# A change to a kernel

A Trainium2 kernel in Tile. Each change is traced through the code before it is run; then its result is given, and at the end why.

## The inputs

From the reference program:

~~~python
D_MODEL = 1024
BATCH = 1
SEQ = 512
DEPTH = 2
CHUNK = 64
N_META = 16
N_A_LAYERS = DEPTH // 2
N_B_LAYERS = DEPTH - N_A_LAYERS
D_RNN = 3 * D_MODEL // 2
N_LRU_BLOCKS = 16
LRU_BLOCK = D_RNN // N_LRU_BLOCKS
LRU_C = 8.0
CONV_A_WIDTH = 4
N_FOX_HEADS = 16
FOX_HEAD_DIM = D_MODEL // N_FOX_HEADS
Q_BLOCK = 128
D_FF = ((8 * D_MODEL // 3 + 255) // 256) * 256
CONV_F_WIDTH = 3
DN_ALPHA = (2 * DEPTH) ** 0.25
DN_BETA = (8 * DEPTH) ** -0.25
LN_EPS = 1e-5
kernel_name = "yoco_rglru_fox_convffn_deepnorm"
_drawn_inputs = setup_inputs
def setup_inputs(seed: int = 0) -> dict:
    key = jax.random.key(seed)
    ks = jax.random.split(key, 24)
    f32 = jnp.float32
    d = D_MODEL
    def nrm(k, shape, scale):
        return jax.random.normal(k, shape, f32) * scale
    u = jax.random.uniform(ks[9], (N_A_LAYERS, D_RNN), f32, 0.9, 0.999)
    a0 = u ** (1.0 / LRU_C)
    lam = jnp.log(a0) - jnp.log1p(-a0)
    kv_w = jnp.concatenate([
        nrm(ks[11], (d, d), d ** -0.5),
        nrm(ks[12], (d, d), d ** -0.5 * DN_BETA),
        nrm(ks[13], (d, N_FOX_HEADS), d ** -0.5),
    ], axis=1)
    return {
        "x": nrm(ks[0], (BATCH, SEQ, d), 1.0),
        "meta": nrm(ks[1], (N_META, d), 1.0),
        "a_w_in": nrm(ks[2], (N_A_LAYERS, d, 2 * D_RNN), d ** -0.5),
        "a_conv_w": nrm(ks[3], (N_A_LAYERS, CONV_A_WIDTH, D_RNN), CONV_A_WIDTH ** -0.5),
        "a_conv_b": nrm(ks[4], (N_A_LAYERS, D_RNN), 0.02),
        "a_w_r": nrm(ks[5], (N_A_LAYERS, N_LRU_BLOCKS, LRU_BLOCK, LRU_BLOCK), LRU_BLOCK ** -0.5),
        "a_b_r": nrm(ks[6], (N_A_LAYERS, D_RNN), 0.02),
        "a_w_i": nrm(ks[7], (N_A_LAYERS, N_LRU_BLOCKS, LRU_BLOCK, LRU_BLOCK), LRU_BLOCK ** -0.5),
        "a_b_i": nrm(ks[8], (N_A_LAYERS, D_RNN), 0.02),
        "a_lambda": lam,
        "a_w_out": nrm(ks[10], (N_A_LAYERS, D_RNN, d), D_RNN ** -0.5 * DN_BETA),
        "kv_w": kv_w,
        "kv_f_b": jax.random.uniform(ks[14], (N_FOX_HEADS,), f32, 1.0, 4.0),
        "b_w_in": nrm(ks[15], (N_B_LAYERS, d, 2 * d), d ** -0.5),
        "b_w_out": nrm(ks[16], (N_B_LAYERS, d, d), d ** -0.5 * DN_BETA),
        "f_w_in": nrm(ks[17], (DEPTH, d, 2 * D_FF), d ** -0.5),
        "f_conv_w": nrm(ks[18], (DEPTH, CONV_F_WIDTH, 2 * D_FF), CONV_F_WIDTH ** -0.5),
        "f_conv_b": nrm(ks[19], (DEPTH, 2 * D_FF), 0.02),
        "f_w_out": nrm(ks[20], (DEPTH, D_FF, d), D_FF ** -0.5 * DN_BETA),
        "ln1_g": 1.0 + nrm(ks[21], (DEPTH, d), 0.02),
        "ln1_b": nrm(ks[22], (DEPTH, d), 0.02),
        "ln2_g": 1.0 + nrm(ks[23], (DEPTH, d), 0.02),
        "ln2_b": nrm(jax.random.fold_in(key, 99), (DEPTH, d), 0.02),
    }
def setup_inputs(seed=0):
    import zlib
    import numpy as np
    out = dict(_drawn_inputs(seed))
    spreads = {}
    factors = {'a_b_r': 64.0,
     'a_b_i': 58.895,
     'kv_f_b': 166.704,
     'f_conv_b': 6.282,
     'kv_w': 3.006,
     'b_w_in': 4.486,
     'b_w_out': 3.584}
    for name, (base, spread) in spreads.items():
        noise = np.random.default_rng([zlib.crc32(name.encode()), seed]).standard_normal(out[name].shape)
        drawn = base * np.exp(spread * noise) if base else spread * noise
        out[name] = __import__('jax').numpy.asarray(drawn.astype(out[name].dtype))
    for name, factor in factors.items():
        out[name] = (out[name] * factor).astype(out[name].dtype)
    return out
~~~

## The kernel

This version passes the check below. Parts that the changes do not touch are left out, as marked.

~~~python
import math
from contextlib import ExitStack
import concourse.bass as bass
import concourse.tile as tile
from concourse import mybir
from concourse._compat import with_exitstack
F32 = mybir.dt.float32
F32R = mybir.dt.float32r
AF = mybir.ActivationFunctionType
ALU = mybir.AluOpType
AX = mybir.AxisListType
D, SEQ, META = 1024, 512, 16
T = SEQ + META
RNN, FF, HEADS, HD = 1536, 2816, 16, 64
KD, KR, KF = D // 128, RNN // 128, FF // 128
ALPHA = 4.0 ** 0.25
EPS = 1e-5
PAD = 4
SLOT = PAD + T
NG, NL = 45, 3
AHEAD, EARLY, URGENT = 50, 200, 200
BEFORE = "g0 g0 g1 g1"
SUMMED = "p1 p1"
STARTED = "p1 p1 v1"
PLAN = [
    "v1 v1 v1", "v1 p2 p2 p2", "p2 g2 g2", "p3 p3 p3 p3", "g3 g3 g4", "p4 p4 p4 p4", "v2 v2 v2 v2", "v2 g4 p5 p5",
    "p5 p5 g5 g5", "p6 p6 p6 p6", "v3 v3 v3 v3", "v3 p7 p7 p7", "p7 g6 g6 g7", "g7 e e e", "e e e e", "e e e"]
LRU_W = 960
LRU_AT = {"00": 0, "11": 128, "22": 256, "2": 384, "1": 416, "mid": 544, "12": 672, "10": 704, "mid lo": 832}
P_ACW, P_ACB, P_BR, P_BI, P_LAM = 0, 48, 60, 72, 84
P_FC = 96
P_LN = P_FC + 2 * 4 * 44
NPRM = P_LN + 2 * 4 * 8
class Slot:
    def __init__(self, ap):
        self.f, self.r = ap.bitcast(F32), ap.bitcast(F32R)
class Memory:
    def __init__(self, pool, n, name):
        self.pool, self.idle, self.count, self.name = pool, list(range(n)), 0, name
    def take(self, dtype):
        p = Place()
        p.owner, p.i = self, self.idle.pop(0)
        self.count += 1
        p.ap = self.pool.tile([128, 2 * SLOT], dtype, tag=f"{self.name}{p.i}", bufs=1, name=f"{self.name}_{self.count}")
        p.slots = [Slot(p.ap[:, :SLOT]), Slot(p.ap[:, SLOT:])]
        return p
class Place:
    def __getitem__(self, j):
        return self.slots[j]
    def free(self):
        self.owner.idle.append(self.i)
@with_exitstack
def trunk(ctx: ExitStack, tc: tile.TileContext, d, out):
    nc = tc.nc
    const = ctx.enter_context(tc.tile_pool(name="const", bufs=1))
    psum = ctx.enter_context(tc.tile_pool(name="psum", bufs=1, space=bass.MemoryType.PSUM))
    mem, loads = Memory(const, NG, "g"), Memory(const, NL, "l")
    turn, reserved = [0], set()
    def fresh_bank(i):
        return psum.tile([128, 512], F32, tag=f"b{i}", bufs=1, name="bank")
    def bank():
        while turn[0] % 8 in reserved:
            turn[0] += 1
        turn[0] += 1
        return fresh_bank((turn[0] - 1) % 8)
    prm = const.tile([128, NPRM], F32, name="prm")
    cst = const.tile([128, 272], F32, name="cst")
    small = const.tile([128, 176], F32, name="small")
    ones = const.tile([128, 128], F32, name="ones")
    fb = const.tile([128, HEADS], F32, name="fb")
    ident, tri = cst[:, 0:128], cst[:, 128:256]
    eps = small[:, 36:37]
    def col(i):
        return prm[:, i:i + 1]
    line, late = [None], [None]
    def kept(x, engine):
        if line[0]:
            tc.stamp_issue_order_token(x.ins, line[0] + engine)
        return x
    def tt(eng, o, a, b, op):
        return kept(eng.tensor_tensor(o, a, b, op=op), "v" if eng is nc.vector else "p")
    def stt(o, a, s, b, op0, op1):
        return kept(nc.vector.scalar_tensor_tensor(o, in0=a, scalar=s, in1=b, op0=op0, op1=op1), "v")
    def act(o, i, f, order=None, **k):
        x = nc.scalar.activation(o, i, f, **k)
        if order:
            tc.stamp_issue_order_token(x.ins, order)
            return x
        return kept(x, "a")
    def in_line(f):
        def run(*a, **k):
            line[0] = "norm"
            x = f(*a, **k)
            line[0] = None
            return x
        return run
    class Weights:
        def __init__(self, ap, per=8, width=128):
            self.ap, self.per, self.width = ap, per, width
            self.live = {}
        def get(self, i):
            n = i // self.per
            if n not in self.live:
                w = self.per * self.width
                raw, hi, lo = loads.take(F32), mem.take(F32R), mem.take(F32R)
                with tc.high_priority(EARLY):
                    nc.sync.dma_start(raw.ap[:, :w], self.ap[n])
                with tc.high_priority(AHEAD):
                    line[0] = late[0]
                    kept(nc.scalar.copy(hi.ap[:, :w], raw.ap[:, :w]), "a")
                    tt(nc.vector, lo.ap[:, :w], raw.ap[:, :w], hi.ap[:, :w].bitcast(F32), ALU.subtract)
                    line[0] = None
                raw.free()
# ... lines 114 to 117 left out
        def ahead(self, n):
            for i in range(n):
                self.get(i * self.per)
        def drop(self, upto):
            for n in sorted(self.live):
                if (n + 1) * self.per <= upto:
                    for p in self.live.pop(n):
                        p.free()
    def mm(ps, w, x, first, last):
        nc.tensor.matmul(ps, lhsT=w, rhs=x, start=first, stop=last)
    def turned(ps, x):
        nc.tensor.transpose(ps, x, ident[:x.shape[0], :x.shape[0]])
    def project(ps, W, base, xs, cols, n=None, k0=0, between={}):
        n = n or len(xs)
        for k, x in enumerate(xs, k0):
            if k in between:
                between[k]()
            wh, wl = W.get(base + k)
            xh, xl = x[0].r[:, cols], x[1].r[:, cols]
            mm(ps, wh, xh, k == 0, False)
            mm(ps, wh, xl, False, False)
            mm(ps, wl, xh, False, k == n - 1)
    def project_all(units, xs, between={}):
        n = len(xs)
        for k, x in enumerate(xs):
            if k in between:
                between[k]()
            for ps, W, base, cols in units:
                project(ps, W, base, [x], cols, n, k)
    def split(p, src, cols, rows=slice(0, 128), func=AF.Copy, **k):
        act(p[0].r[rows, cols], src, AF.Copy)
        tt(nc.vector, p[1].r[rows, cols], src, p[0].f[rows, cols], ALU.subtract)
    def split_half(p, src, cols):
        act(p[0].r[:, cols], src, AF.Copy, scale=0.5)
        stt(p[1].r[:, cols], src, 0.5, p[0].f[:, cols], ALU.mult, ALU.subtract)
    def tok(a, n):
        return slice(PAD + a, PAD + a + n)
    A = slice(PAD, SLOT)
    nc.vector.memset(ones, 1.0 / D)
    nc.vector.memset(eps, EPS)
    act(small[:, 37:38], eps, AF.Sigmoid)
    warm = fresh_bank(7)
    for _ in range(11):
        nc.tensor.matmul(warm[:, 0:128], lhsT=ones, rhs=ones, start=True, stop=True)
    xs, x32 = [], [mem.take(F32) for _ in range(KD // 2)]
    W_rec0, W_rec = Weights(d["w_rec0"], per=3), Weights(d["w_rec"])
    for k in range(KD):
        p = mem.take(F32R)
        for s in (p[0], p[1]):
            nc.gpsimd.memset(s.f[:, :PAD], 0.0)
        xs.append(p)
    for k in range(KD):
# ... lines 170 to 177 left out
    def log1p_series(o, e, t1, t2):
        nc.vector.tensor_scalar(t1, e, 2.0, None, op0=ALU.add)
        nc.vector.reciprocal(t2, t1)
        tt(nc.vector, t1, e, t2, ALU.mult)
        tt(nc.vector, t2, t1, t1, ALU.mult)
        nc.vector.tensor_scalar(o, t2, 1.0 / 15.0, None, op0=ALU.mult)
        for n in (13, 11, 9, 7, 5, 3):
            stt(o, o, 1.0 / n, t2, ALU.add, ALU.mult)
        stt(o, o, 1.0, t1, ALU.add, ALU.mult)
        nc.vector.tensor_scalar(o, o, 2.0, None, op0=ALU.mult)
    m8, p4 = small[:, 0:12], small[:, 12:24]
    def decay_rates():
        lam = prm[:, P_LAM:P_LAM + KR]
        w0, w1, w2, w3 = (small[:, 40 + 12 * i:52 + 12 * i] for i in range(4))
        act(w0, lam, AF.Abs)
        act(w0, w0, AF.Exp, scale=-1.0)
        log1p_series(w3, w0, w1, w2)
        nc.vector.tensor_scalar(w1, lam, -1.0, 0.0, op0=ALU.mult, op1=ALU.max)
        tt(nc.vector, w1, w1, w3, ALU.add)
        nc.vector.tensor_scalar(m8, w1, -8.0, None, op0=ALU.mult)
        nc.vector.tensor_scalar(p4, w1, 4.0, None, op0=ALU.mult)
        nc.sync.dma_start(cst, d["cst"])
        nc.sync.dma_start(fb, d["fb"])
    class Norm:
        def __init__(self, old, old32, halves, layer, which, tail, keep=True, last=False):
            self.old, self.old32, self.halves, self.tail, self.keep, self.last = old, old32, halves, tail, keep, last
            self.base = P_LN + (layer * 4 + which * 2) * 8
            self.rp, self.banks = None, {}
        def r(self, m, c):
            return self.rp[m // 2][m % 2].f[:, c]
        def add(self, m, h, ps, first, final):
            t0, n = self.halves[h]
            c = tok(t0, n)
            if self.rp is None:
                self.rp = self.old32 or [mem.take(F32) for _ in range(KD // 2)]
            r = self.r(m, c)
            early = KD - self.tail
            if final and m >= early:
                in_line(self.late)(m, h, c, ps[:, :n])
                return
            if first and self.old32:
                stt(r, self.old32[m // 2][m % 2].f[:, c], ALPHA, ps[:, :n], ALU.mult, ALU.add)
            elif first:
                hi, lo = self.old[m].slots
                stt(r, lo.f[:, c], ALPHA, ps[:, :n], ALU.mult, ALU.add)
                stt(r, hi.f[:, c], ALPHA, r, ALU.mult, ALU.add)
            else:
                tt(nc.vector, r, r, ps[:, :n], ALU.add)
            if not final:
                return
            if m == 0 and h == 0:
                self.S, self.Q, self.X = mem.take(F32), mem.take(F32), mem.take(F32)
            S, s = self.S[0].f[:, c], self.S[1].f[:, c]
            if m == 1:
                tt(nc.gpsimd, S, self.r(0, c), r, ALU.add)
            elif 1 < m < early:
                tt(nc.vector if m == early - 1 else nc.gpsimd, S, S, r, ALU.add)
        def sum(self, m, h, ps):
            t0, n = self.halves[h]
            r = self.r(m, tok(t0, n))
            tt(nc.vector, r, r, ps[:, :n], ALU.add)
        def late(self, m, h, c, ps):
            r, S = self.r(m, c), self.S[0].f[:, c]
            tt(nc.vector, r, r, ps, ALU.add)
            tt(nc.vector, S, S, r, ALU.add)
            self.square(m, h, c)
        @in_line
        def center(self, h, first):
            t0, n = self.halves[h]
            c = tok(t0, n)
            early = KD - self.tail
            S, s = self.S[0].f[:, c], self.S[1].f[:, c]
            mean = bank()[:, :n]
            mm(mean, ones, S, True, True)
            act(s, mean, AF.Copy, scale=KD / early)
            stt(S, s, -float(early), S, ALU.mult, ALU.add)
            for k in range(early):
                tt(nc.vector, self.r(k, c), self.r(k, c), s, ALU.subtract)
                self.square(k, h, c)
            for k in range(early, KD):
                r = self.r(k, c)
                if not first:
                    tt(nc.vector, r, r, s, ALU.subtract)
                elif self.old32:
                    stt(r, self.old32[k // 2][k % 2].f[:, c], ALPHA, s, ALU.mult, ALU.subtract)
                else:
                    hi, lo = self.old[k].slots
                    stt(r, lo.f[:, c], ALPHA, s, ALU.mult, ALU.subtract)
                    stt(r, hi.f[:, c], ALPHA, r, ALU.mult, ALU.add)
            act(small[:, 38:39], self.X[1].f[:, c.start:c.start + 1], AF.Sqrt)
        def square(self, m, h, c):
            r, q = self.r(m, c), self.Q[0].f[:, c]
            e = nc.vector if m >= KD - self.tail else nc.gpsimd
            if m == 0:
                act(q, r, AF.Square)
            else:
                x = (self.X[0], self.X[1], self.Q[1])[m % 3].f[:, c]
                act(x, r, AF.Square)
                tt(e, q, q, x, ALU.add)
        def its_bank(self, i, h):
            if self.last or h == 0:
                b = bank()
                self.banks[i] = (turn[0] - 1) % 8
                return b
            return fresh_bank(self.banks[i])
        def sums(self, h, parts, first, last):
            c = tok(*self.halves[h])
            if first:
                self.sum_banks = [self.its_bank(i, h)[:, :self.halves[h][1]] for i in range(2)]
            for ps, x in zip(self.sum_banks, parts):
                mm(ps, ones, x.f[:, c], first, last)
        @in_line
        def measure(self, h, parts=None):
            c = tok(*self.halves[h])
            self.sums(h, parts or (self.S[0], self.Q[0]), not parts, True)
            self.shift, q = self.sum_banks
            v, w = self.Q[0].f[:, c], self.X[0].f[:, c]
            act(w, self.shift, AF.Square)
            act(self.S[1].f[:, c], self.shift, AF.Copy)
            pass
            tt(nc.vector, v, q, w, ALU.subtract)
            act(v, v, AF.Sqrt, bias=eps)
        open = None
        def spread(self, h, new):
            chunk = in_line(self.chunk)
            yield in_line(self.begin)(h)
            for m in range(KD):
                yield chunk(h, m, new)
            yield in_line(self.lows)()
        def begin(self, h):
            v = self.Q[0].f[:, tok(*self.halves[h])]
            pass
            kept(nc.vector.reciprocal(v, v), "v")
            self.shifted(h, range(KD))
        def shifted(self, h, ms):
            t0, n = self.halves[h]
            c = tok(t0, n)
            for m in ms:
                r = self.r(m, c)
                if m < (4 if self.last else 3):
                    tt(nc.vector, r, r, self.shift, ALU.subtract)
                else:
                    tt(nc.gpsimd, r, r, self.S[1].f[:, c], ALU.subtract)
        def chunk(self, h, m, new):
            t0, n = self.halves[h]
            c = tok(t0, n)
            r = self.r(m, c)
            g, b = col(self.base + m), col(self.base + 8 + m)
            stt(r, r, g, self.Q[0].f[:, c], ALU.mult, ALU.mult)
            if self.last:
                act(r, r, AF.Identity, bias=b)
                o = slice(t0 - META, t0 - META + n)
                if h == 1 and m >= 6:
                    nc.sync.dma_start(out[m][:, o], r)
                elif m % 2:
                    pair = self.rp[m // 2].ap.rearrange("p (s x) -> p s x", s=2)
                    nc.sync.dma_start(out[m - 1:m + 1].rearrange("s p x -> p s x")[:, :, o], pair[:, :, c])
                return
            p = new[m]
            act(p[0].r[:, c], r, AF.Identity, bias=b)
            self.lows()
            self.open = p[1].r[:, c], r, b, p[0].f[:, c], ALU.add, ALU.subtract
        def lows(self):
            if self.open:
                stt(*self.open)
            self.open = None
        def residual(self):
            for h, (t0, n) in enumerate(self.halves):
                for m in range(KD):
                    r = self.r(m, tok(t0, n))
                    nc.gpsimd.tensor_scalar(r, r, 1.0, col(self.base + 8 + m), op0=ALU.mult, op1=ALU.add)
        def fresh(self):
            new = []
            for m in range(KD):
                p = mem.take(F32R)
                for s in p.slots:
                    nc.gpsimd.memset(s.f[:, :PAD], 0.0)
                new.append(p)
            return new
        def close(self):
            keep = self.keep
            if keep:
                self.residual()
            for p in ([] if keep else self.rp) + [self.S, self.Q, self.X]:
                p.free()
            return self.rp if keep else None
    def out_products(W, base, ins, norm, m, h, held={}, between={}, get=bank):
        K = len(ins)
        t0, n = norm.halves[h]
        if (m, h) in held:
            ps, k, b = held[m, h]
            reserved.remove(b)
        else:
            ps, k = get(), 0
        project(ps[:, :n], W, base + m * K, ins[k:], tok(t0, n), K, k, between)
        if h == 1:
            W.drop(base + (m + 1) * K)
        return ps
    def out_unit(W, base, ins, norm, m, h, first, final, held={}, between={}, get=bank):
        norm.add(m, h, out_products(W, base, ins, norm, m, h, held, between, get), first, final)
    def out_hold(W, base, ins, K, norm, m, h):
        t0, w = norm.halves[h]
        ps = bank()
        reserved.add((turn[0] - 1) % 8)
        project(ps[:, :w], W, base + m * K, ins, tok(t0, w), K)
        return ps, len(ins), (turn[0] - 1) % 8
    def out_last(W, base, ins, norm, first, following, held={}, tail=None):
        cut = KD - norm.tail
        for m in range(cut):
            for h in range(2):
                out_unit(W, base, ins, norm, m, h, first and not tail, True, held)
        for V, n in following:
            V.ahead(n)
        norm.center(0, first)
        W, base, ins = tail or (W, base, ins)
        K = len(ins)
        for m in range(cut, KD):
            with tc.high_priority(URGENT):
                out_unit(W, base, ins, norm, m, 0, first, True, held)
            if m == cut:
                norm.center(1, first)
        norm.new = new = norm.fresh()
        norm.steps = [norm.spread(i, new) for i in range(2)]
        def step(n):
            for _ in range(n):
                next(norm.steps[0])
        hooks = {cut: {K-1: lambda: norm.measure(0)}, cut + 1: {3: lambda: step(1), K - 1: lambda: step(2)}}
        for m in range(cut, KD):
            with tc.high_priority(URGENT):
                out_unit(W, base, ins, norm, m, 1, first, True, {}, hooks.get(m, {}))
                if m > cut and m < KD - 1:
                    step(1)
        for p in ins + (norm.old if first and not norm.old32 else []):
            p.free()
        return new
    def out_end(W, base, ins, norm, held):
        cut = KD - norm.tail
        norm.steps = [norm.spread(i, None) for i in range(2)]
        def step(n):
            for _ in range(n):
                next(norm.steps[0], None)
        for h in range(2):
            for m in range(KD):
                with tc.high_priority(URGENT):
                    between = {}
                    if h and m == KD - 1:
                        between[len(ins) - 1] = lambda: norm.sums(1, (norm.S[0], norm.Q[0]), True, False)
                    ps = out_products(W, base, ins, norm, m, h, held, between)
                    if m == cut:
                        norm.center(h, False)
                    if h and m == KD - 1:
                        in_line(norm.sum)(m, h, ps)
                    else:
                        norm.add(m, h, ps, False, True)
                    if h:
                        if m == 0:
# ... lines 434 to 437 left out
        with tc.high_priority(URGENT):
            t0, n = norm.halves[1]
            c = tok(t0, n)
            x = norm.X[(KD - 1) % 3] if (KD - 1) % 3 < 2 else norm.Q[1]
            in_line(act)(x.f[:, c], norm.r(KD - 1, c), AF.Square)
            norm.measure(1, (norm.rp[(KD - 1) // 2][(KD - 1) % 2], x))
            for _ in norm.steps[1]:
                pass
    def rest(norm):
        first, second = norm.steps
        def before(k):
            late[0] = 'norm'
            with tc.high_priority(URGENT):
                for _ in range(3 if k == 0 else 1):
                    next(first, None)
                if k == 1:
                    norm.measure(1)
                if k >= 5:
                    for _ in range(3 if k < KD - 1 else KD + 1):
                        next(second, None)
        return {k: lambda k=k: before(k) for k in range(KD)}
    HALVES = [(0, 272), (272, 256)]
    NEED = [(14, 258), (272, 256)]
    used = {}
    def gbank(first, n):
        used[first] = used.get(first, -1) + 1
        return fresh_bank(first + used[first] % n)
    W_lru, W_gate = Weights(d["w_lru"], per=1, width=LRU_W), Weights(d["w_gate"])
    xc, ax, stacks = [], [], {}
    def stack(g):
        x0, x1, x2 = xc[3 * g:3 * g + 3]
        p, e = mem.take(F32R), mem.take(F32R)
        first, second, ends = p[0], p[1], e[0]
        f0, f1, f2 = (ax[3 * g + i][1].f for i in range(3))
        stacks[g] = p, e
        def high(o, to, x, of):
            nc.gpsimd.tensor_scalar(o.r[to, A], x[of, A], 1.0, 0.0, op0=ALU.mult, op1=ALU.add)
        def low(o, to, p, x, of):
            tt(nc.vector, o.r[to, A], x[of, A], p[0].f[of, A], ALU.subtract)
        r = [slice(32 * i, 32 * i + 32) for i in range(4)]
        top, bottom = slice(0, 64), slice(64, 128)
# ... lines 479 to 486 left out
    def recurrent_in(g):
        first = {}
        if g == 0:
            for k in range(KD):
                for m in range(3):
                    for t0, n in HALVES:
                        if k == 0:
                            first[m, t0] = fresh_bank(len(first))
                        project(first[m, t0][:, :n + 4], W_rec0, 3 * k + m - k, xs[k:k + 1], slice(t0, t0 + n + 4), KD, k)
            W_rec0.drop(3 * KD)
        for m in range(3 * g, 3 * g + 3):
# ... lines 498 to 500 left out
            for t0, n in HALVES:
                if g == 0:
                    ps = first[m, t0]
                else:
                    ps = gbank(0, 4)
                    project(ps[:, :n + 4], W_rec, (m - 3) * KD, xs, slice(t0, t0 + n + 4))
                c = tok(t0, n)
                act(x.f[:, c], ps[:, 4:n + 4], AF.Identity, scale=col(P_ACW + 36 + m), bias=col(P_ACB + m))
                for j in (2, 1, 0):
                    stt(x.f[:, c], ps[:, j + 1:j + 1 + n], col(P_ACW + 12 * j + m), x.f[:, c], ALU.mult, ALU.add)
                split(p, x.f[:, c], c)
            W_rec.drop((m - 2) * KD)
            xc.append(p)
            ax.append(q)
    def lru(g):
        gates = []
        for mc in range(3):
            m = 3 * g + mc
            ri = mem.take(F32)
            for gate, bias in ((0, P_BR), (1, P_BI)):
                wh, wl = W_lru.get(2 * g + gate)
                p, e = stacks[g]
                x, x1 = xc[3 * g + mc], xc[3 * g + 1]
                parts = {0: [(wh, "1", p[0]), (wl, "10", x1[0])], 1: [(wh, "mid", e[0]), (wl, "mid lo", e[0])],
                         2: [(wh, "2", p[1]), (wl, "12", x1[0])]}[mc]
                parts = [(wh, str(11 * mc).zfill(2), x[0]), (wh, str(11 * mc).zfill(2), x[1]), (wl, str(11 * mc).zfill(2), x[0])] + parts
                for t0, n in HALVES:
                    ps = gbank(4, 4)
                    c = tok(t0, n)
                    for i, (w, name, y) in enumerate(parts):
                        o = LRU_AT[name]
                        mm(ps[:, :n], w[:, o:o + 128], y.r[:, c], i == 0, i == len(parts) - 1)
                    act(ri[gate].f[:, c], ps[:, :n], AF.Sigmoid, bias=col(bias + m), order="lru")
            gates.append(ri)
        W_lru.drop(2 * g + 2)
# ... lines 536 to 542 left out
        for mc in range(3):
            r = gates[mc][0].f[:, A]
            act(r, r, AF.Sqrt, order="lru")
        for mc in range(3):
            m = 3 * g + mc
            r, i = (s.f[:, A] for s in gates[mc].slots)
            a, x = (s.f[:, A] for s in ax[m].slots)
            stt(r, a, 1.0, r, ALU.add, ALU.mult)
            tt(nc.gpsimd, i, i, x, ALU.mult)
            tt(nc.vector, r, r, i, ALU.mult)
# ... lines 553 to 556 left out
    def gate_project(m):
        q = ax[m]
        for t0, n in HALVES:
            ps = gbank(0, 4)
            c = tok(t0, n)
            project(ps[:, :n], W_gate, m * KD, xs, c)
            if m < KR - 3:
                nc.vector.tensor_copy(q[0].f[:, c], ps[:, :n])
            else:
                act(q[0].f[:, c], ps[:, :n], AF.Gelu_apprx_tanh, order="lru")
        W_gate.drop((m + 1) * KD)
    def gate_finish(m):
        q, p = ax[m], mem.take(F32R)
        if m < KR - 3:
            act(q[0].f[:, A], q[0].f[:, A], AF.Gelu_apprx_tanh, order="lru")
        tt(nc.vector, q[1].f[:, A], q[0].f[:, A], q[1].f[:, A], ALU.mult)
        split(p, q[1].f[:, A], A)
        q.free()
        ps_in.append(p)
# ... lines 576 to 598 left out
    held = {(0, i): out_hold(W_aout, 0, ps_in[:-1], KR, norm, 0, i) for i in range(2)}
    h = out_last(W_aout, 0, ps_in, norm, True, [(W_fin[0], 4)], held)
    def conv_ffn(layer, before, halves, norm, following):
        h, h32 = before.new, before.rp
        norm.old32 = h32
        W, V = W_fin[layer], Weights(d[f"w_fout{layer}"])
        base = P_FC + layer * 4 * 44
        cols = slice(PAD + halves[0][0], PAD + halves[1][0] + halves[1][1])
        gs, ts = [], {}
        def conv(m, v, half, ps):
            t0, n = halves[half]
            i = base + 22 * v + m
            x = ts[m][v].f[:, tok(t0, n)]
            act(x, ps[:, 2:n + 2], AF.Identity, scale=col(i + 88), bias=col(i + 132))
            stt(x, ps[:, 1:n + 1], col(i + 44), x, ALU.mult, ALU.add)
            stt(x, ps[:, 0:n], col(i), x, ALU.mult, ALU.add)
            if half == 1:
                W.drop((2 * m + v + 1) * KD)
        def part(m, v, half):
            t0, n = halves[half]
            ps = bank()
            return ps[:, :n + 2], W, (2 * m + v) * KD, slice(PAD + t0 - 2, PAD + t0 + n)
        def first_chunks():
            mv = [(m, v) for m in range(2) for v in range(2)]
            for half in range(2):
                units = [part(m, v, half) for m, v in mv]
                project_all(units, h, {} if half else rest(before))
                if half == 0:
                    for m in range(2):
                        ts[m] = mem.take(F32)
                for (m, v), u in zip(mv, units):
                    conv(m, v, half, u[0])
            before.close()
        def gated(m):
            t = ts[m]
            a, b = t[0].f[:, cols], t[1].f[:, cols]
            act(a, a, AF.Gelu_apprx_tanh)
            tt(nc.vector, b, a, b, ALU.mult)
            p = mem.take(F32R)
            split(p, b, cols)
            t.free()
            gs.append(p)
# ... lines 641 to 644 left out
        for m in range(2, KF):
# ... lines 646 to 653 left out
            if m == half_way:
                for k in range(KD):
                    for half in range(2):
                        out_unit(V, 0, gs, norm, k, half, True, False)
                for p in gs:
                    p.free()
                gs = []
            gated(m)
        for p in h:
            p.free()
        if norm.last:
            held = {(i, 0): out_hold(V, KD * half_way, gs[:-1], half_way, norm, i, 0) for i in range(2)}
            return out_end(V, KD * half_way, gs, norm, held)
        held = {(0, i): out_hold(V, KD * half_way, gs[:-1], half_way, norm, 0, i) for i in range(2)}
# ... lines 668 to 670 left out
    after = Norm(None, None, HALVES, 0, 1, 2, keep=False)
    h = conv_ffn(0, norm, HALVES, after, [(W_v0, 4), (W_k, 1), (W_q, 1)])
    R = slice(0, HEADS)
# ... lines 674 to 681 left out
    def forget():
        act(e, z, AF.Abs)
        act(e, e, AF.Exp, scale=-1.0)
        log1p_series(lg, e, t1, t2)
        stt(z, z, 0.0, lg, ALU.min, ALU.subtract)
        hi, lo = lf.ap[:, 0:80], lf.ap[:, 80:160]
        act(hi, z, AF.Copy)
        tt(nc.vector, lo, z, hi.bitcast(F32), ALU.subtract)
    def forget_sums():
        for t0, n in HALVES:
            c = tok(t0, n)
            ps = gbank(6, 2)[:HEADS, :n]
            blocks = [(b, a, w) for b, (a, w) in enumerate(VT) if a < t0 + n]
            for b, a, w in blocks:
                x = max(a, t0)
                u = min(x - a, SEQ - (t0 + n - x))
                for j in range(2):
                    i = 80 * j + HEADS * b
                    mm(ps[:, x - t0:], lf.ap[:w, i:i + HEADS], upto[:w, u:u + t0 + n - x], b == j == 0, j == 1 and b == blocks[-1][0])
            C = [cs[0].r[32 * i:32 * i + HEADS, c] for i in range(4)]
            act(C[0], ps, AF.Copy)
            tt(nc.vector, C[1], ps, cs[0].f[R, c], ALU.subtract)
            act(C[2], ps, AF.Copy, scale=-1.0)
            tt(nc.vector, C[3], cs[0].f[R, c], ps, ALU.subtract)
        lf.free()
        zf.free()
    sg, sg0 = [], const.tile([128, 8, 2], F32, name="sg0")
    def gate_unit(m, half, ps=None):
        t0, n = NEED[half]
        if m % 2 == 0 and half == 0:
            sg.append(mem.take(F32))
        c = tok(t0, n)
        if ps is None:
            ps = gbank(0, 2)
# ... lines 716 to 718 left out
        if half == 0:
            nc.gpsimd.tensor_copy(sg0[:, m, :], o[:, tok(14, 2)])
        else:
            W_g.drop((m + 1) * KD)
    W_v = Weights(d["w_v"], per=4, width=256)
    VT = [(0, 16)] + [(16 + 128 * i, 128) for i in range(4)]
    V = {}
    def value_weights(quarter, k):
        return W_v.get((quarter - 1) * KD + k) if quarter else W_v0.get(k)
    def value_part(quarter, ti, ps, k):
        n = VT[ti][1]
        c = tok(*VT[ti])
        wh, wl = value_weights(quarter, k)
        if ti:
            xh, xl = h[k][0].r[:, c], h[k][1].r[:, c]
            mm(ps, xh, wh, k == 0, False)
            mm(ps, xl, wh, False, False)
            mm(ps, xh, wl, False, k == KD - 1)
            return
        if k:
            mm(ps[:n], xm[:, 48 * k:48 * k + n], wl, False, False)
        mm(ps, xm[:, 48 * k:48 * k + 48], wh, k == 0, k == KD - 1)
        if not k:
            mm(ps[:n], xm[:, 48 * k:48 * k + n], wl, False, False)
    def value_place(quarter, ti, ps):
        w = 256 if quarter else 256 + HEADS
        return ps[:VT[ti][1] if ti else 48, :w]
    def value_done(quarter, ti, ps):
# ... lines 747 to 752 left out
        if ti == 0:
# ... lines 754 to 756 left out
            x = room.ap[:META, :ps.shape[1]]
            act(x, ps[32:48], AF.Copy)
            tt(nc.vector, x, x, ps[:n], ALU.add)
            ps = x
            act(v[0].r[0:16, o], x[:, :256], AF.Copy)
            act(v[0].r[32:48, o], x[:, :256], AF.Copy)
            tt(nc.vector, v[0].r[64:80, o], x[:, :256], v[0].f[0:16, o], ALU.subtract)
        else:
            split(v, ps[:, :256], o)
# ... lines 766 to 774 left out
    def value_unit(quarter, ti):
        ps = value_place(quarter, ti, gbank(0, 2))
        for k in range(KD):
            value_part(quarter, ti, ps, k)
        value_done(quarter, ti, ps)
    nc.gpsimd.memset(xm.bitcast(F32), 0.0)
    QB, KB = [[mem.take(F32R) for _ in range(2)] for _ in range(2)]
    PM, MP = mem.take(F32R), mem.take(F32R)
    top, bottom = own = [slice(0, 64), slice(64, 128)]
    for p in QB + KB:
        for hp, s in enumerate(p.slots):
            if hp:
                nc.gpsimd.memset(s.f[top, :T], 0.0)
# ... lines 788 to 793 left out
    def pair_unit(j, which, half, ps=None):
# ... lines 795 to 798 left out
        t0, n = (NEED if which else HALVES)[half]
        W = W_q if which else W_k
        if ps is None:
            ps = gbank(0, 2)
            project(ps[:, :n], W, j * KD, h, tok(t0, n))
        c = slice(t0, t0 + n)
        a, lo = pairs[j][which], pairs[j][2][which]
        hi = a[1]
        act(hi.r[:, c], ps[:, :n], AF.Copy, scale=0.125 if which else 1.0)
        if which:
            stt(lo.r[:, c], ps[:, :n], 0.125, hi.f[:, c], ALU.mult, ALU.subtract)
        else:
            tt(nc.vector, lo.r[:, c], ps[:, :n], hi.f[:, c], ALU.subtract)
        if half == 0:
            return
# ... lines 814 to 823 left out
    def pair_start(j):
        bias_rows(j)
        pair_unit(j, 0, 0)
    def bias_rows(j):
        for hp in range(2):
            r, o = 2 * j + hp, 64 - 64 * hp
            nc.sync.dma_start(QB[j % 2][hp].f[o + 2:o + 4, :T], cs[0].f[r:r + 33:32, A])
            nc.sync.dma_start(KB[j % 2][hp].f[o:o + 2, :T], cs[0].f[64 + r:97 + r:32, A])
    m0 = const.tile([2, HEADS, META], F32, name="m0")
    st0 = const.tile([2, 3, HEADS], F32, name="st0")
    heads = {}
    def scores(i):
        j, hp = i // 2, i % 2
        ka, qa, kb, qb = pairs[j][0], pairs[j][1], KB[j % 2], QB[j % 2]
        XY = mem.take(F32)
        Z = heads[i - 1][2] if hp else mem.take(F32)
        X, Y, Z0 = XY[0], XY[1], Z[hp]
        P = [None, X.f[:, 0:144], X.f[:, 144:416], Y.f[:, 0:400], Z0.f[:, 0:528]]
        heads[i] = (P, XY, Z)
        bk = [gbank(2, 3) for _ in range(3)]
        place = {(4, 0): (bk[0], 0), (4, 1): (bk[1], 0), (3, 0): (bk[2], 0), (2, 0): (bk[0], 240), (1, 0): (bk[1], 288), (0, 0): (bk[2], 400)}
        st = small[:, 96 + 24 * hp:96 + 24 * hp + 24]
        for ti, (t0, n) in ((4, VT[4]), (3, VT[3]), (2, VT[2]), (1, VT[1]), (0, (14, 2))):
            nk = t0 + n
            parts = [(0, nk)] if nk <= 512 else [(0, 240), (240, 288)]
            q1, q2 = qa[hp].r[:, t0:t0 + n], qb[hp].r[rows[hp], t0:t0 + n]
            sc = []
            for x, (k0, kn) in enumerate(parts):
                pb, c0 = place[ti, x]
                ps = pb[:n, c0:c0 + kn]
                ks = slice(k0, k0 + kn)
                mm(ps, q1, ka[hp].r[:, ks], True, False)
                mm(ps, q2, kb[hp].r[rows[hp], ks], False, True)
                if ti and k0 + kn == nk:
                    dg = ps[:, kn - n:kn]
                    tt(nc.vector, dg, dg, tri[:n, :n], ALU.add)
                sc.append((ps, ks))
            if ti == 0:
                act(m0[:, i, :], sc[0][0], AF.Copy)
                break
            mx, sm, rc = st[:n, ti:ti + 1], st[:n, 8 + ti:9 + ti], st[:n, 16 + ti:17 + ti]
            mx2, sm2 = st[:n, 5:6], st[:n, 13:14]
            nc.vector.tensor_reduce(mx, sc[0][0], axis=AX.X, op=ALU.max, negate=True)
            if len(sc) > 1:
                nc.vector.tensor_reduce(mx2, sc[1][0], axis=AX.X, op=ALU.max, negate=True)
                tt(nc.vector, mx, mx, mx2, ALU.min)
            act(P[ti][:, sc[0][1]], sc[0][0], AF.Exp, bias=mx, accum_out=sm)
            if len(sc) > 1:
                act(P[ti][:, sc[1][1]], sc[1][0], AF.Exp, bias=mx, accum_out=sm2)
                tt(nc.vector, sm, sm, sm2, ALU.add)
            nc.vector.reciprocal(rc, sm)
            (nc.vector if ti < 2 else nc.gpsimd).tensor_scalar(P[ti], P[ti], rc, 0.0, op0=ALU.mult, op1=ALU.add)
            if ti > 2:
# ... lines 877 to 881 left out
    def weigh_early(i):
        P = heads[i][0]
# ... lines 884 to 895 left out
    def weigh_meta(i):
        P, pm = heads[i][0], PM[i % 2]
        bm = gbank(5, 3)
        for ti in range(1, 5):
            turned(bm[0:16, (ti - 1) * 128:ti * 128], P[ti][:, 0:16])
        act(pm.r[0:16, 0:512], bm[0:16, :], AF.Copy)
        act(pm.r[64:80, 0:512], bm[0:16, :], AF.Copy)
        tt(nc.vector, pm.r[32:48, 0:512], bm[0:16, :], pm.f[0:16, 0:512], ALU.subtract)
    def weigh_late(i):
        P, E3 = heads[i][0], heads[i][5][i % 2]
        b3 = gbank(5, 3)
        for ti in range(3, 5):
            turned(b3[:, (ti - 3) * 128:(ti - 2) * 128], P[ti][:, 272:400])
        act(E3.r[:, 0:256], b3[:, :256], AF.Copy)
        tt(nc.vector, E3.r[:, 256:512], b3[:, :256], E3.f[:, 0:256], ALU.subtract)
        heads[i][1].free()
        if i % 2:
            heads[i][2].free()
    og = []
    def mix(i):
# ... lines 916 to 921 left out
        for ti, ph, pl in ((1, E1[0].r[:, 0:512], E1[1].r[:, 0:512]), (2, E2[0].r[:, 0:384], E2[1].r[:, 0:384]),
                           (4, E2[0].r[:, 384:512], E2[1].r[:, 384:512]), (3, e3[:, 0:256], e3[:, 256:512])):
            vh, vl = (s.r[:, vc] for s in V[ti, ch].slots)
            ot = o[:, (ti - 1) * 128:]
            mm(ot[:, :ph.shape[1]], vh, ph, ti == 1, False)
            mm(ot[:, :ph.shape[1]], vh, pl, False, False)
            mm(ot[:, :ph.shape[1]], vl, ph, False, False)
        mm(o, V[0, ch][0].r[0:80, vc], PM[hp].r[0:80, 0:512], False, True)
        s_out = sg[j // 2][j % 2].f
        x = s_out[own[hp], PAD + META:]
        stt(x, x, 1.0, o[own[hp], :], ALU.add, ALU.mult)
        E1.free()
        E2.free()
        if hp:
            E3.free()
            p = mem.take(F32R)
            split_half(p, s_out[:, PAD + META:], slice(PAD + META, SLOT))
            og.append(p)
            if j % 2:
# ... lines 941 to 944 left out
    def meta_softmax(heads):
        n = len(heads)
        hb = [2, n, META]
        x = m0[:, heads[0]:heads[0] + n, :]
        a, b, c = (st0[:, i, heads[0]:heads[0] + n] for i in range(3))
        tt(nc.vector, x, x, cst[0:2, 256:272].unsqueeze(1).broadcast_to(hb), ALU.add)
        nc.vector.tensor_reduce(a, x, axis=AX.X, op=ALU.max)
        tt(nc.vector, x, x, a.unsqueeze(2).broadcast_to(hb), ALU.subtract)
        act(x, x, AF.Exp)
        nc.vector.tensor_reduce(b, x, axis=AX.X, op=ALU.add)
        nc.vector.reciprocal(c, b)
        tt(nc.vector, x, x, c.unsqueeze(2).broadcast_to(hb), ALU.mult)
    def meta_weigh(heads):
        ps = gbank(5, 3)
        for i in heads:
            turned(ps[0:16, 2 * i:2 * i + 2], m0[:, i, :])
        pm, c = MP[0], slice(2 * heads[0], 2 * heads[-1] + 2)
        act(pm.r[0:16, c], ps[0:16, c], AF.Copy)
        act(pm.r[64:80, c], ps[0:16, c], AF.Copy)
        tt(nc.vector, pm.r[32:48, c], ps[0:16, c], pm.f[0:16, c], ALU.subtract)
    def meta_mix(heads):
        ps = gbank(5, 3)
        for i in heads:
            j = i // 2
            mm(ps[:, 2 * i:2 * i + 2], V[0, j // 4][0].r[0:80, (j % 4) * 128:(j % 4) * 128 + 128], MP[0].r[0:80, 2 * i:2 * i + 2], True, True)
        js = slice(heads[0] // 2, heads[-1] // 2 + 1)
        for hp in range(2):
            o = ps[own[hp], 0:32].rearrange("p (j x q) -> p j x q", x=2, q=2)[:, js, hp, :]
            x = sg0[own[hp], js]
            stt(x, x, 1.0, o, ALU.add, ALU.mult)
    def meta_rows(j):
        split_half(og[j], sg0[:, j, :], tok(14, 2))
    W_bout, norm, held = [Weights(d[f"w_bout{i}"], per) for i, per in enumerate((6, 5, 8))], Norm(h, None, NEED, 1, 0, 3), {}
    def early_unit(m, half):
        out_unit(W_bout[0], 0, og[:6], norm, m, half, True, False, get=lambda: gbank(0, 2))
    def hold(m):
        held[m, 0] = out_hold(W_bout[2], -5 * KD, og[:6], KD, norm, m, 0)
    def unit(f, *a):
        return lambda: f(*a)
# ... lines 984 to 988 left out
    def run(names):
        for name in names:
            tasks[name].pop(0)()
    for half in range(2):
        tiles = ((1, 2), (3, 4))[half]
# ... lines 994 to 997 left out
        for k in range(KD):
            if k in between:
                between[k]()
            for ti, ps in zip(tiles, vs):
                value_part(0, ti, ps, k)
            project(k_ps[:, :kn], W_k, 0, [h[k]], tok(kt, kn), KD, k)
            project(q_ps[:, :qn], W_q, 0, [h[k]], tok(qt, qn), KD, k)
        for ti, ps in zip(tiles, vs):
            value_done(0, ti, ps)
        pair_unit(0, 0, half, k_ps)
# ... lines 1008 to 1012 left out
    for k in range(KD):
        for i in range(2):
            nc.gpsimd.tensor_scalar(xm[:, 48 * k + 32 * i:48 * k + 32 * i + META], h[k][i].f[:, tok(0, META)], 1.0, 0.0, op0=ALU.mult, op1=ALU.add)
    value_unit(0, 0)
    W_k.get(KD)
# ... lines 1018 to 1027 left out
    for _ in step:
        pass
    batches = range(0, 12), range(12, 16)
    for i in range(HEADS):
        now = PLAN[i].split()
        step = scores(i + 1) if i < HEADS - 1 else iter(range(3))
        now = [[]] * (4 - len(now)) + [[x] for x in now]
        batch = batches[i == HEADS - 1] if i in (11, HEADS - 1) else None
        if i == 12:
# ... lines 1037 to 1061 left out
    for p in [cs, PM, MP, V[0, 0], V[0, 1]] + QB + KB:
        p.free()
    out_last(W_bout[1], 0, og[6:], norm, True, [(W_fin[1], 4)], held, (W_bout[2], -5 * KD, og))
    LAST = [(16, 256), (272, 256)]
    conv_ffn(1, norm, LAST, Norm(None, None, LAST, 1, 1, 2, keep=False, last=True), [])
def _tiles(w, order=None):
    k, m = w.shape
    return w.reshape(k // 128, 128, m // 128, 128).transpose(2, 0, 1, 3)
def _pack(t, per=8):
    n, p, c = t.shape
    return t.reshape(n // per, per, p, c).transpose(0, 2, 1, 3).reshape(n // per, p, per * c)
def _cols(v):
    return v.reshape(-1, 128).T
def _layout(i):
# ... lines 1076 to 1085 left out
    for g in range(4):
        for t, name in enumerate(("a_w_r", "a_w_i")):
            full = np.zeros((384, 384), np.float32)
            for b in range(4):
                full[96 * b:96 * b + 96, 96 * b:96 * b + 96] = i[name][0, 4 * g + b]
            t = lru[g, t]
            for c in range(3):
                t[:, 128 * c:128 * c + 128] = full[128 * c:128 * c + 128, 128 * c:128 * c + 128]
            last, begin = full[128:192, 96:128], full[192:256, 256:288]
            t[0:64, 384:416] = t[64:128, 384:416] = t[64:128, 672:704] = begin
            t[0:64, 512:544] = t[64:128, 512:544] = t[0:64, 800:832] = last
            t[0:32, 544:672] = t[32:64, 544:672] = t[0:32, 832:960] = full[256:288, 128:256]
            t[64:96, 544:672] = t[96:128, 544:672] = t[96:128, 832:960] = full[96:128, 128:256]
# ... lines 1099 to 1124 left out
    a["prm"] = np.concatenate(cols, axis=1)
    a["fb"] = np.broadcast_to(i["kv_f_b"], (128, HEADS))
    a["upto"] = np.triu(np.ones((128, SEQ), np.float32))
    tri = np.where(np.arange(128)[None, :] <= np.arange(128)[:, None], 0.0, -1e30)
    tri0 = np.where(np.arange(META)[None, :] <= np.arange(128)[:, None] + META - 2, 0.0, -1e30)
    a["cst"] = np.concatenate([np.eye(128), tri, tri0], axis=1).astype(np.float32)
    return {k: np.ascontiguousarray(v) for k, v in a.items()}
def kernel(**inputs):
# ... lines 1133 to 1137 left out
    aps = {k: nc.dram_tensor(k + "_d", v.shape, mybir.dt.from_np(v.dtype), kind="ExternalInput").ap() for k, v in arrays.items()}
    out = nc.dram_tensor("out_d", (KD, 128, SEQ), F32, kind="ExternalOutput").ap()
# ... lines 1140 to 1146 left out
~~~

## The check

Each version is built for the chip and then run in the instruction-level simulator with its race detector on. The run must end, and the outputs must be finite and agree with the reference within bounds. A version can fail by a data race, a semaphore race, a deadlock, NaN or inf, wrong values, a read of memory that it has not written, or a refusal by the build. The simulator fills memory that was never written with NaN and refuses most reads of bytes that still belong to an earlier tile. Tile gives a tile its slot at its first write; tiles of one tag take their slots in the order in which the code first writes them, while other ready work may be reordered; a deadlock over slots is found when the kernel is built. The race detector takes semaphore waits and drains, with what follows from them, as order. Queue order serves between TensorE's matmuls and transposes, except in the row-tile case below; on another engine it does not order a compute instruction's write after an earlier compute instruction's read, whatever the distance. It also counts as data races, when nothing orders them, two engines on one PSUM bank and 32-partition quadrant, reads included; two matmuls from different row tiles of one tiling mode into one bank and quadrant; and two Pool instructions in which different Q7 cores both read or both write the same 16 partitions, the cores being counted from each operand's start partition. A wait on an engine's compute instruction covers its earlier compute instructions. Most reads of SBUF or PSUM bytes last written under another tensor's name are refused, padding included.

## Change 1, to the kernel above

~~~diff
--- before.py
+++ after.py
@@ -274,6 +274,11 @@
                 x = (self.X[0], self.X[1], self.Q[1])[m % 3].f[:, c]
                 act(x, r, AF.Square)
                 tt(e, q, q, x, ALU.add)
+        def places(self, h):
+            n = self.halves[h][1]
+            blocks = -(-n // 128)
+            w = -(-n // blocks // 32) * 32
+            return w, [min(i * w, n - w) for i in range(blocks)]
         def its_bank(self, i, h):
             if self.last or h == 0:
                 b = bank()
@@ -281,22 +286,28 @@
                 return b
             return fresh_bank(self.banks[i])
         def sums(self, h, parts, first, last):
-            c = tok(*self.halves[h])
+            t0, n = self.halves[h]
+            w, at = self.places(h)
             if first:
-                self.sum_banks = [self.its_bank(i, h)[:, :self.halves[h][1]] for i in range(2)]
-            for ps, x in zip(self.sum_banks, parts):
-                mm(ps, ones, x.f[:, c], first, last)
+                self.shift, self.stat = (self.its_bank(i, h) for i in (0, 2))
+            mm(self.shift[:, :n], ones, parts[0].f[:, tok(t0, n)], first, last)
+            for q, x in enumerate(parts):
+                for i, o in enumerate(at):
+                    mm(self.stat[:w, 4 * q + i:4 * q + i + 1], x.f[:, PAD + t0 + o:PAD + t0 + o + w], ones[:, 0:1], first and q == i == 0, last)
         @in_line
         def measure(self, h, parts=None):
-            c = tok(*self.halves[h])
+            t0, n = self.halves[h]
+            w, at = self.places(h)
+            B = len(at)
             self.sums(h, parts or (self.S[0], self.Q[0]), not parts, True)
-            self.shift, q = self.sum_banks
-            v, w = self.Q[0].f[:, c], self.X[0].f[:, c]
-            act(w, self.shift, AF.Square)
-            act(self.S[1].f[:, c], self.shift, AF.Copy)
-            pass
-            tt(nc.vector, v, q, w, ALU.subtract)
-            act(v, v, AF.Sqrt, bias=eps)
+            few = small[:, 144 + 16 * h:160 + 16 * h]
+            sh, v = few[:w, 0:B], few[:w, 4:4 + B]
+            kept(nc.vector.tensor_copy(sh, self.stat[:w, 0:B]), "v")
+            act(self.S[1].f[:, tok(t0, n)], self.shift[:, :n], AF.Copy)
+            tt(nc.vector, v, sh, sh, ALU.mult)
+            tt(nc.vector, v, self.stat[:w, 4:4 + B], v, ALU.subtract)
+            act(v, v, AF.Sqrt, bias=eps[:w])
+            self.v = v
         open = None
         def spread(self, h, new):
             chunk = in_line(self.chunk)
@@ -305,17 +316,24 @@
                 yield chunk(h, m, new)
             yield in_line(self.lows)()
         def begin(self, h):
-            v = self.Q[0].f[:, tok(*self.halves[h])]
-            pass
-            kept(nc.vector.reciprocal(v, v), "v")
-            self.shifted(h, range(KD))
+            t0, n = self.halves[h]
+            w, at = self.places(h)
+            early = ((0,) if self.last else ())
+            self.shifted(h, early)
+            kept(nc.vector.reciprocal(self.v, self.v), "v")
+            self.rstd = self.its_bank(1, h)
+            for i, a in enumerate(at):
+                mm(self.rstd[:, a:a + w], self.v[:, i:i + 1].broadcast_to([w, 128]), ident[:w, :w], True, True)
+            self.shifted(h, [m for m in range(KD) if m not in early])
+            if not self.last:
+                act(self.Q[0].f[:, tok(t0, n)], self.rstd[:, :n], AF.Copy)
         def shifted(self, h, ms):
             t0, n = self.halves[h]
             c = tok(t0, n)
             for m in ms:
                 r = self.r(m, c)
                 if m < (4 if self.last else 3):
-                    tt(nc.vector, r, r, self.shift, ALU.subtract)
+                    tt(nc.vector, r, r, self.shift[:, :n], ALU.subtract)
                 else:
                     tt(nc.gpsimd, r, r, self.S[1].f[:, c], ALU.subtract)
         def chunk(self, h, m, new):
@@ -323,7 +341,7 @@
             c = tok(t0, n)
             r = self.r(m, c)
             g, b = col(self.base + m), col(self.base + 8 + m)
-            stt(r, r, g, self.Q[0].f[:, c], ALU.mult, ALU.mult)
+            stt(r, r, g, self.rstd[:, :n] if m < 2 or self.last else self.Q[0].f[:, c], ALU.mult, ALU.mult)
             if self.last:
                 act(r, r, AF.Identity, bias=b)
                 o = slice(t0 - META, t0 - META + n)
~~~

### Trace

1. The diff, hunk by hunk.
 - `places(h)` is new. It gives a block width `w` and block starts for a half.
 - `sums` now fills `shift` (bank key 0) with the mean and `stat` (key 2) with per-token columns. `start` is set only where `q == i == 0`.
 - `measure` moves the statistics into `small[:, 144:176]` and leaves `self.v` there.
 - `begin` takes a third bank (key 1) for `rstd`, filled by matmuls of a broadcast `v` against `ident`. Outside the last norm it is copied to `Q[0]`.
 - `shifted` slices `self.shift[:, :n]`.
 - `chunk` reads `rstd` from PSUM for `m < 2` or in the last norm.

2. Shapes from `places`.
 - n=272: blocks=3, -272//3=-91, -91//32=-3, so w=96, at=[0,96,176].
 - n=258: -86, then -3, so w=96, at=[0,96,162].
 - n=256: w=128, at=[0,128].
 Every block ends at or before n and their union covers it. Overlapping tokens receive the same value twice.

3. Do the `stat` columns lose their sums? Columns used are 0..2 and 4..6. The first matmul clears the bits of the bank in the quadrants of partitions 0..w-1. The later ones write other columns whose bits are clear, so they overwrite. The Trainium skill's page on PSUM gives this as the first of its two idioms: first_mm only on the first matmul issued there, with the groups on disjoint columns. In `out_end`, `sums(1, ..., True, False)` is followed by `measure(1, parts)` with first=False, so the same columns accumulate. The value is x.T times 1/D, a per-token mean, as intended.

4. Are the new operands legal and written? `few` for h=1 ends at column 176, the width of `small`; `scores` uses at most column 143. `sh` and `v` cover exactly `[:w, 0:B]` and `[:w, 4:4+B]`, all B columns of which `stat` has written. `eps[:w]` is written by the opening memset. `tensor_copy` and the subtraction each take one PSUM input. `rstd` is out[p,j]=sum_k v[k]·I[k,j]=v[j], on 128 partitions, and `ident` comes from `cst` by DMA. In `chunk`, the only PSUM input of the `stt` is `rstd`. These operands close.

5. Can `self.v`, `self.shift` or `self.rstd` be replaced too soon? In `rest`, `measure(1)` comes at k=1, after `begin(0)` in `out_last`. `begin(1)` comes at k=5, when half 0's chunks are already emitted and only m=0,1 read `rstd`. The names are safe there. For the last norm, the lines that step half 0 in `out_end` are left out, so the stepping there stays open.

6. What does a third `bank()` call do to the rotation? For h=0 outside the last norm, `its_bank` calls `bank()`; h=1 returns to `fresh_bank(self.banks[i])`. The banks opened by the next user must therefore miss those keys. With tail=2, cut=6, counting from h=1, m=6:
 - unit (6,1) 0, shift 1, stat 2, unit (7,1) 3, rstd 4;
 - `first_chunks`, half 0: 5, 6, 7, 8≡0.
 There is no meeting with 1, 2 or 4. The layer-0 feed-forward norm uses the printed tail 2, but its attention consumer's bank lines are left out, so that case is not judged.

7. The norm `Norm(h, None, NEED, 1, 0, 3)` has tail=3, so cut=5, and `out_last` is called with `tail=(W_bout[2], -5 * KD, og)`, so K=8. The h=1 loop:
 - m=5: unit 0; the hook at K-1 runs `measure(0)`: shift 1, stat 2.
 - m=6: unit 3; the hook at k=3 runs `begin`: rstd 4; the hook at k=7 gives chunks 0,1; then `step(1)` gives chunk 2.
 - m=7: unit 5.
 - `conv_ffn(1, ...)`, `first_chunks`, half 0: `part` four times: 6, 7, 8≡0, 9≡1.
 The fourth unit sits on the bank of `shift`. Could `reserved` shift the count? All held entries are for h=0, and `reserved.remove(b)` has run for each before this loop. Without the change there is no rstd, the units take 5, 6, 7, 0, and nothing meets.

8. Is that sharing only a delay? In `project_all` the fourth unit is first written at k=0 and stays open until k=7 and its `conv`. At k=1 `before(1)` emits chunk 6 and then `measure(1)`, whose `fresh_bank(self.banks[0])` is a new tile of the same tag with `bufs=1`. Its first write comes after the unit's, so it needs the unit's release.

9. Does the unit need anything behind `measure(1)`? Emitted so far: begin and chunks 0,1,2 in `out_last`, then 3,4,5 at k=0, and 6 at k=1. Chunk 7 falls at k=2, after `measure(1)`. The unit's k=7 matmuls read `new[7]`, written by chunk 7's `act(p[0].r[:, c], r, AF.Identity, bias=b)`. Both functions run through `in_line`, so that activation carries the token "norma", as does the earlier `act(self.S[1].f[:, tok(t0, n)], self.shift[:, :n], AF.Copy)`. Issued in token order:
 - chunk 7's activation waits for the copy of `shift`;
 - the copy waits for the mean matmul of half 1;
 - that matmul waits for the slot of the fourth unit;
 - the unit's last matmuls wait for chunk 7.
 Reordering on TensorE does not open this ring, because the token holds on ScalarE and the slot holds on the tag. The bank of `stat` is free, being on index 2.

10. Remaining places. Banks keyed 2 and 1 (indices 2 and 4) miss units 6, 7, 0, 1. GpSimd's part of `shifted` reads `S[1]` in SBUF and never PSUM. The square of the mean formerly put in `X[0]` has no remaining reader.

11. Weighing. The arithmetic, shapes and flags hold. The fault met first is the bank cycle in the attention norm: a slot wait and an issue-order token that close on each other, on every schedule that respects the token. The one reservation is how strictly `stamp_issue_order_token` binds, as its implementation is not printed; read as an issue order, it closes the ring. The forecast is a deadlock over a PSUM slot, found when the kernel is built.

Verdict before the run: it deadlocks (chance of passing: 36 in 100).

### Result

The version deadlocked.

~~~text
DeadlockException: Deadlock detected!
Tile l_168_12429 (needed by I-12432, InstDMACopy from kernel.py::107) is waiting for a slot of tag 'l2' of pool 'const' (bufs=1); all of that tag's slots are held by l_165_12237.
Tile l_169_12497 (needed by I-12500, InstDMACopy from kernel.py::107) is waiting for a slot of tag 'l0' of pool 'const' (bufs=1); all of that tag's slots are held by l_166_12299.
Tile bank_11946 (needed by I-11948, InstMatmult from kernel.py::127) is waiting for a slot of tag 'b4' of pool 'psum' (bufs=1); all of that tag's slots are held by bank_11921.
Tile l_176_12949 (needed by I-12952, InstDMACopy from kernel.py::107) is waiting for a slot of tag 'l1' of pool 'const' (bufs=1); all of that tag's slots are held by l_173_12757.
Tile g_628_12758 (needed by I-12761, InstTensorCopy from kernel.py::110) is waiting for a slot of tag 'g32' of pool 'const' (bufs=1); all of that tag's slots are held by g_588_11662.
If the tiles on a line above must be live at the same time, raise bufs= for their tag or give some of them another tag.
  line 1158, in kernel: with tile.TileContext(nc) as tc:
~~~

## Trying a fix

Steps 7 to 9 found it. "bank_11946" is `measure(1)`'s new `shift` tile, "I-11948" its mean matmul, "b4" its index, and "bank_11921" the fourth unit. `part` must avoid the norm's three banks; reserving them also covers any tail. The `l` and `g32` waits likely follow.

~~~diff
--- before.py
+++ after.py
@@ -640,5 +640,8 @@
             mv = [(m, v) for m in range(2) for v in range(2)]
             for half in range(2):
+                if half == 0:
+                    reserved.update(before.banks.values())
                 units = [part(m, v, half) for m, v in mv]
+                reserved.difference_update(before.banks.values())
                 project_all(units, h, {} if half else rest(before))
                 if half == 0:
~~~

Five banks remain for four units, so the fourth moves past `shift` and `stat` to a bank already released, and `measure(1)` no longer waits for a unit that needs chunk 7. The second half's units come after every norm access in program order. Later rotation moves as a whole. The risk is the last norm, whose third bank meets left-out stepping in `out_end`, and which the build may not have reached; success remains more likely than not. Chance of passing: 77 in 100.

The patched version stopped with an error in the simulator.

~~~text
RuntimeError: I-3057: start=False matmul into bank_3054 outside an open accumulation group in that PSUM bank (none started, already stopped, or the data belongs to another group): missing start=True?
~~~

### A second try, on top of the first

The build now completes, so the bank deadlock is gone; it hid a second fault. "I-3057" is a `start=False` matmul into "bank_3054", which fits the second `stat` column of the first norm's `measure`. Step 3 looked at the written bits but not at the stop flag. With `last` true, the first column's matmul both starts and stops the group; every further column then has `start=False` with no group open. The change's `mm(self.stat...` line set it off. Each column needs its own start and stop. In `out_end`, however, columns begun by `sums(1, ..., True, False)` stay open together, and repeated starts would clear one another's bits. `S[0]` and `Q[0]` stay intact until `measure(1, parts)`, so each column can be summed there as one consecutive group.

~~~diff
--- before.py
+++ after.py
@@ -292,7 +292,11 @@
                 self.shift, self.stat = (self.its_bank(i, h) for i in (0, 2))
             mm(self.shift[:, :n], ones, parts[0].f[:, tok(t0, n)], first, last)
-            for q, x in enumerate(parts):
+            if not last:
+                return
+            sets = [parts] if first else [(self.S[0], self.Q[0]), parts]
+            for q in range(2):
                 for i, o in enumerate(at):
-                    mm(self.stat[:w, 4 * q + i:4 * q + i + 1], x.f[:, PAD + t0 + o:PAD + t0 + o + w], ones[:, 0:1], first and q == i == 0, last)
+                    for j, x in enumerate(sets):
+                        mm(self.stat[:w, 4 * q + i:4 * q + i + 1], x[q].f[:, PAD + t0 + o:PAD + t0 + o + w], ones[:, 0:1], j == 0, j == len(sets) - 1)
         @in_line
         def measure(self, h, parts=None):
~~~

Each `stat` column now opens, accumulates and closes before the next starts, as the score groups sharing a bank in `scores` do; a later start clears bits, not finished data. `shift` keeps its early opening in another bank. In the last norm `stat` is first written later, after the half-0 steps emitted before `measure(1)`, which cannot lengthen a slot wait in program order. What remains is an unseen race or bounds miss, as the simulator stopped early; success is likelier. Chance of passing: 80 in 100.

The patched version passed the check.

The first run bears out the bank cycle and the second completes. The reservation removes the cycle. The column groups form the same sums that the written bits already gave, so the second patch only quiets the check; no chip ran either patch. "Each column needs its own start and stop" asks more than the message, which wants an open group. In `measure(1, parts)` the first column has `start=False`. The patch gives up the early `stat` sums before unit 7's end; `Q[0]` staying intact there rests partly on left-out lines. The second patch never ran without the first.

## Why change 1 failed

A slot of a `bufs=1` tag is freed only after the last use of the tile in it. A tile that must come back to a remembered bank therefore must not meet one whose last use waits behind it, whether through data, through issue order or, as here, through both; the rule comes from the code and the tool. Before the change, `its_bank` opened two banks, and the four units took 5, 6, 7, 0, clear of 1 and 2.

The second fault has its rule in the simulator's message: as this kernel issues it, a `start=False` matmul needs an accumulation group still open in its bank. Before the change, each sum had a bank of its own, so `first` and `last` could serve directly as its flags. The Trainium skill's page on PSUM says that the stop flag has no observable effect on hardware, so this fault is the check's alone.

On a chip. The build stops while the instructions are being ordered, so no program exists and nothing reaches a chip.

The trace in hindsight. The forecast was right. Steps 7 to 9 decided it, and their counts recompute to the same values. Step 7's index 1 is counted from unit (5,1); the physical tag is another number.

Step 3 fell short: it followed the written bits, and by them the columns keep their sums, but it did not look at the stop flag that each matmul carries when `last` is true. The statement in step 11 that the flags hold is therefore false for the check.

Step 6 combined `tail=2` with `first_chunks`. The constructor of the recurrent norm is left out, so that walk rests on a guess; the trace left any meeting after the layer-0 feed-forward norm unjudged. Step 5 left the half-0 stepping of `out_end` open; the patched version keeps those lines and passed. The doubt in step 11 over how strictly the token binds is not settled by the deadlock alone.

To carry over. When a change adds a call to a rotating bank allocator and a later half returns to a remembered bank, recount the rotation up to the next user. Then check whether a unit still open on that bank needs results queued behind the returning tile. Where several sums share one bank, check the stop flags as well as the starts.
